# A change to a kernel

A Trainium2 kernel in Tile. Each change is traced through the code before it is run; then its result is given, and at the end why.

## The inputs

From the reference program:

~~~python
D_MODEL = 1024
BATCH = 1
SEQ = 512
DEPTH = 1
N_META = 16
NORM_EPS = 1e-6
SSM_WIDTH = D_MODEL // 2
SSM_GROUP = 16
SSM_GROUPS = SSM_WIDTH // SSM_GROUP
SSM_STATE = 64
ML_WIDTH = D_MODEL
ML_HEADS = 4
ML_HEAD_DIM = ML_WIDTH // ML_HEADS
ML_CHUNK = 64
ML_CONV = 4
ML_QKV_BLOCK = 4
PEER_HEADS = 8
PEER_NKEYS = 128
PEER_EXPERTS = PEER_NKEYS * PEER_NKEYS
PEER_TOPK = 16
PEER_QDIM = 256
PEER_HALF = PEER_QDIM // 2
PEER_TOKEN_BLOCK = 256
IN_COLS = SSM_WIDTH + 2 * ML_WIDTH + 2 * D_MODEL
kernel_name = "hybrid_s5_mlstm_peer_block"
~~~

The reference program's inputs, by name, type and shape:

~~~text
x: float32 [1, 512, 1024]
meta_tokens: float32 [16, 1024]
norm1_g: float32 [1, 1024]
w_in: float32 [1, 1024, 4608]
ssm_a_re: float32 [1, 32, 64]
ssm_a_im: float32 [1, 32, 64]
ssm_log_dt: float32 [1, 32]
ssm_b_re: float32 [1, 32, 64, 16]
ssm_b_im: float32 [1, 32, 64, 16]
ssm_c_re: float32 [1, 32, 16, 64]
ssm_c_im: float32 [1, 32, 16, 64]
ssm_d: float32 [1, 512]
ssm_w_glu: float32 [1, 512, 512]
ssm_b_glu: float32 [1, 512]
w_ssm_out: float32 [1, 512, 1024]
ml_conv_w: float32 [1, 4, 1024]
ml_conv_b: float32 [1, 1024]
ml_wq: float32 [1, 256, 4, 4]
ml_wk: float32 [1, 256, 4, 4]
ml_wv: float32 [1, 256, 4, 4]
ml_w_if: float32 [1, 3072, 8]
ml_b_if: float32 [1, 8]
ml_norm_g: float32 [1, 1024]
ml_skip: float32 [1, 1024]
w_ml_out: float32 [1, 1024, 1024]
w_out: float32 [1, 1024, 1024]
norm2_g: float32 [1, 1024]
peer_w_q: float32 [1, 1024, 2048]
peer_sub_keys: float32 [1, 8, 2, 128, 128]
peer_u: float32 [1, 16384, 1024]
peer_v: float32 [1, 16384, 1024]
final_norm_g: float32 [1024]
~~~

## The kernel

This version passes the check below. Parts that the changes do not touch are left out, as marked.

~~~python
import math
from contextlib import ExitStack
import numpy as np
import concourse.bass as bass
import concourse.tile as tile
from concourse import mybir
from concourse.masks import make_identity
from concourse._compat import with_exitstack
F32 = mybir.dt.float32
F32R = mybir.dt.float32r
BF16 = mybir.dt.bfloat16
F16 = mybir.dt.float16
I32 = mybir.dt.int32
U32 = mybir.dt.uint32
AF = mybir.ActivationFunctionType
OP = mybir.AluOpType
AX = mybir.AxisListType
PSUM = bass.MemoryType.PSUM
DRAM = bass.MemoryType.DRAM
P = 128
D = 1024
NK = D // P
# ... lines 23 to 25 left out
NT = S // P
# ... lines 27 to 30 left out
L = 8
NC_ = T // L
# ... lines 33 to 35 left out
PH = 8
NKEY = 128
TOPK = 16
NSEG = 2 * PH
NEG = -3.0e38
CNT = [TOPK // (a + 1) for a in range(TOPK)]
# ... lines 42 to 47 stand in the diff
TWO_PI = 2.0 * math.pi
MAGIC = 12582912.0
def f32(ap):
    return ap.bitcast(F32)
@with_exitstack
def tile_hybrid_block(ctx: ExitStack, tc: tile.TileContext, a: dict, out: bass.AP, dbg: dict | None = None):
    nc = tc.nc
    V, A, PE, GP, SY = nc.vector, nc.scalar, nc.tensor, nc.gpsimd, nc.sync
    def dump(name, ap):
        if dbg is not None and name in dbg:
            SY.dma_start(dbg[name], ap)
    cst = ctx.enter_context(tc.tile_pool(name="cst", bufs=1))
    dram = ctx.enter_context(tc.tile_pool(name="dram", bufs=1, space=DRAM))
    ident = cst.tile([P, P], F32, name="ident")
    make_identity(nc, ident)
    def split(hi, lo, src, eng=V):
        A.activation(hi, src, AF.Copy)
        return eng.tensor_tensor(lo, src, f32(hi), op=OP.subtract)
    def mm3(ps, lh, ll, rh, rl, first, last, pin=None):
        i_ = PE.matmul(ps, lh, rh, start=first, stop=False)
# ... lines 68 to 71 left out
    def rsqrt(o, e, t, p, pin=lambda i_: i_):
        i_ = pin(V.tensor_scalar(o.bitcast(I32), e.bitcast(I32), -0.5, float(0x5f3759df), op0=OP.mult, op1=OP.add))
        pin(V.tensor_tensor(t, o, o, op=OP.mult))
        pin(V.tensor_tensor(t, t, e, op=OP.mult))
        pin(V.tensor_scalar(p, t, 0.375, -1.25, op0=OP.mult, op1=OP.add))
        pin(V.tensor_tensor(t, t, p, op=OP.mult))
        pin(V.scalar_tensor_tensor(o, t, 1.875, o, op0=OP.add, op1=OP.mult))
        pin(V.tensor_tensor(t, o, o, op=OP.mult))
        pin(V.scalar_tensor_tensor(t, t, -0.5, e, op0=OP.mult, op1=OP.mult))
        return i_, pin(V.scalar_tensor_tensor(o, t, 1.5, o, op0=OP.add, op1=OP.mult))
    def rsqrt_cols(pool, ms, n, tag, scale=1.0, more=None, pin=lambda i_: i_):
# ... lines 83 to 85 left out
        elif scale == 1.0:
            V.tensor_scalar(e, ms, EPS, None, op0=OP.add)
        else:
            V.tensor_scalar(e, ms, scale, EPS, op0=OP.mult, op1=OP.add)
        o = pool.tile([P, n], F32, name=f"{tag}o", tag=f"{tag}o")
        t = pool.tile([P, n], F32, name=f"{tag}t", tag=f"{tag}t")
        p = pool.tile([P, n], F32, name=f"{tag}p", tag=f"{tag}p")
        rsqrt(o, e, t, p, pin)
# ... lines 94 to 100 stand in the diff
    xh, xl, blanks = front(tc, a, dbg, cst, dram, xnp, ident, h2d, xsd, gds, x0, qt01, dump, split, mm3, rsqrt, rsqrt_cols)
    peer(tc, a, out, dbg, cst, dram, xh, xl, blanks, ident, h2d, xsd, gds, x0, qt01, dump, split, mm3, rsqrt_cols)
def front(tc, a, dbg, cst, dram, xnp, ident, h2d, xsd, gds, x0, qt01, dump, split, mm3, rsqrt, rsqrt_cols):
    nc = tc.nc
    V, A, PE, GP, SY = nc.vector, nc.scalar, nc.tensor, nc.gpsimd, nc.sync
    es = ExitStack()
    with es:
        lng = es.enter_context(tc.tile_pool(name="lng", bufs=1))
        wp = es.enter_context(tc.tile_pool(name="wp", bufs=2))
        sm = es.enter_context(tc.tile_pool(name="sm", bufs=1))
# ... lines 111 to 125 left out
        def wload(src, name, nk=NK, eng=SY):
            raw = wp.tile([P, NK, P], F32, tag="wraw", name=f"{name}_w", bufs=2)
            eng.dma_start(raw[:, :nk] if len(src.shape) == 3 else raw.rearrange("p (b k) n -> p b k n", b=2), src)
            return raw
        def wblock(src, name, nk=NK, raw=None, on=None):
            if raw is None:
                raw = wload(src, name, nk)
# ... lines 133 to 135 left out
            h_ = A.activation(hi[:, :nk], raw[:, :nk], AF.Copy)
            if on is not None:
                highs.append(later(h_, on))
            i_ = tt(lo[:, :nk], raw[:, :nk], f32(hi[:, :nk]), OP.subtract, GP if nblk[0] == 2 or nblk[0] > NG + 8 else V)
            if nblk[0] > NG + 6 and blank:
                blanks.append(later(SY.dma_start(blank.pop(0), zero.unsqueeze(1).to_broadcast([P, 2, D])), i_))
# ... lines 142 to 146 left out
        def small(name, shape, src=None, eng=None, dt=F32):
            t = sm.tile(list(shape), dt, name=name)
            if src is not None:
                (eng or GP).dma_start(t, src)
            return t
        def tt(o, x, y, op, eng=V):
# ... lines 153 to 160 stand in the diff
        wu = [None] * 4
        for k in range(0, NK, 2):
            SY.dma_start(xr[k // 4][:, k % 4:k % 4 + 2], a["xt"][k // 2])
            if k < 4:
                wu[k // 2] = wload(a["w_in"][k // 2], f"wu{k // 2}", eng=A)
        par = sm.tile([P, sum(n for _, n in PAR)], F32, name="par")
        SY.dma_start(par, a["par"])
# ... lines 168 to 177 left out
        GP.memset(bif, 0.0)
        for n in range(2):
            GP.dma_start(bif[H * n:H * (n + 1)], a["b_if"][:, n:n + 1])
        phase["pool"] = p5.enter_context(tc.tile_pool(name="p5", bufs=1))
        parb = half("parb", "pD0", (P, 4, NP_, CH))
        SY.dma_start(parb.rearrange("p x q c -> p (x q c)"), a["parb"])
        b_r, b_i, c_r, c_i = (parb[:, n] for n in range(4))
        wif = half("wif", "pBr", (P, 3, NK, 4, 8))
        SY.dma_start(wif.rearrange("p n k d g -> p (n k d g)"), a["w_if"])
# ... lines 187 to 189 left out
        GP.memset(bmask, 1.0)
        GP.affine_select(bmask, bmask, pattern=[[-4, 32], [0, 4]], compare_op=OP.is_ge, fill=0.0, base=0,
                         channel_multiplier=1)
        GP.affine_select(bmask, bmask, pattern=[[4, 32], [0, 4]], compare_op=OP.is_ge, fill=0.0, base=3,
                         channel_multiplier=-1)
        def blockdiag(o, w, b0, nb, eng=GP):
            sh = [P, nb, 32, 4]
            tt(o.rearrange("p b (n d) -> p b n d", d=4), w[:, b0:b0 + nb].unsqueeze(2).to_broadcast(sh),
               bmask.unsqueeze(1).to_broadcast(sh), OP.mult, eng)
        ion = s5p[:, 5].rearrange("p q c -> p (q c)")[:, :NC_]
        GP.iota(ion, pattern=[[1, NC_]], base=0, channel_multiplier=0, allow_small_or_imprecise_dtypes=True)
        ones = small("ones", (P, 1))
        GP.memset(ones, 1.0)
# ... lines 203 to 209 left out
        for k in range(NK):
            x_, h_, l_ = (x[k // 4][:, k % 4] for x in (xr, xnh, xnl))
            xhs = A.activation(h_, x_, AF.Copy, scale=g1[:, k:k + 1])
# ... lines 213 to 219 left out
            elif k == NK - 1:
                wu[0] = wu0
                wu[1] = wblock(a["w_in"][1], "wu1", raw=wu[1], on=xhs)
        sq = half("sqt", "mix0")
        for k in range(NK):
            o = sq[:, (0, 1, 2, 3)[k] if k < 2 else 2 + k % 2]
            later(A.activation(o, xr[k // 4][:, k % 4], AF.Square), xhs)
            if k and k != 6:
                tt(sq[:, k // 7], sq[:, 2 if k == 7 else 0], o, OP.add)
# ... lines 229 to 254 left out
        V.tensor_scalar(nn, nn, MAGIC, None, op0=OP.subtract)
# ... lines 256 to 264 left out
        A.activation(m8, ar, AF.Exp, scale=float(L))
# ... lines 266 to 276 left out
        def cmul(o_r, o_i, x_r, x_i, y_r, y_i, t, eng=V):
# ... lines 278 to 317 left out
        ut = half("ut", "mix1", (P, 4, L, NC_))
# ... lines 319 to 336 left out
        V.tensor_reduce(wqk, wt4, axis=AX.X, op=OP.add)
# ... lines 338 to 348 left out
        V.tensor_scalar(r8, r8, float(L), None, op0=OP.mult)
# ... lines 350 to 353 left out
        V.tensor_scalar(nt_, nt_, MAGIC, None, op0=OP.subtract)
# ... lines 355 to 547 left out
        A.activation(et_, et_, AF.Exp, scale=-1.0)
        V.tensor_scalar(yt_, et_, 2.0, None, op0=OP.add)
# ... lines 550 to 555 left out
        V.scalar_tensor_tensor(zt_, zt_, 1.0, yt_, op0=OP.add, op1=OP.mult)
        V.tensor_scalar(xt_, xt_, 0.0, None, op0=OP.min)
# ... lines 558 to 568 left out
        V.tensor_tensor_scan(fl, rst, lf, 0.0, op0=OP.mult, op1=OP.add)
        V.tensor_tensor_scan(mr, lf, li, 0.0, op0=OP.add, op1=OP.max)
# ... lines 571 to 578 left out
        A.activation(em, mr, AF.Exp, scale=-1.0)
# ... lines 580 to 692 left out
        GP.affine_select(cmask, cmask, pattern=[[1, P]], compare_op=OP.is_ge, fill=-1.0e30, base=0,
                         channel_multiplier=-1)
# ... lines 695 to 804 left out
        def wout(c, slots):
            got = []
            for n in range(2):
                th = half(f"woh{c}{n}", slots[2 * n], (P, 4, 512), F32R)
                tl = half(f"wol{c}{n}", slots[2 * n + 1], (P, 4, 512), F32R)
                for m in range(2):
                    raw = wp.tile([P, 2, 512], F32, tag="wraw", name=f"wo{c}{n}{m}", bufs=2)
# ... lines 812 to 818 left out
        for i in range(NT):
            t = (x0, x12[:, 0], x12[:, 1], x3q[:, 0])[i]
            later(A.dma_start(t, a["x"][i * P:(i + 1) * P, :]), xhs)
            xs.append(t)
        g2, ss2 = None, []
        for c, slots in ((0, ("pA1", "pB0", "mix0", "xmt0")), (1, ("xct0", "xct1", "pA0", "pB1"))):
            wo = wout(c, slots)
            if c == 1:
                g2 = wp.tile([P, D], F32, tag="wraw", name="g2", bufs=2)
                A.dma_start(g2, a["g2"].to_broadcast([P, D]))
# ... lines 829 to 842 left out
            def query(s_, n):
                t = slice(n * S // 2, (n + 1) * S // 2)
                if n == 0:
                    qp.append(pmm(f"q{s_}"))
# ... lines 847 to 849 left out
            for i in range(NT):
# ... lines 851 to 856 left out
                if c == 0:
                    ss2.append(sm.tile([P, 2], F32, name=f"ss2{i}"))
                A.activation(sqj[:, cc], xs[i][:, cc], AF.Square, scale=1.0 / math.sqrt(D), accum_out=ss2[i][:, c:c + 1])
# ... lines 860 to 864 left out
                if i == 1:
                    xn12, xn3 = half("xn12", "pA1", (P, 2, D)), half("xn3", "pB0", (P, 2, D))
                xn = (xn12[:, 0], xn12[:, 1], xn3[:, 0])[i - 1] if i else x0
# ... lines 868 to 870 left out
                waiting.append((i, xn))
                if i < 2:
                    turned_(*waiting.pop())
            if c:
                for s_ in range(2):
                    query(s_, 0)
                    turned_(*waiting.pop(0))
                for s_ in range(2):
                    query(s_, 1)
        if dbg is not None and "h2" in dbg:
            SY.dma_start(dbg["h2"], h2d)
    return xh, xl, blanks
def peer(tc, a, out, dbg, cst, dram, xh, xl, blanks, ident, h2d, xsd, gds, x0, qt01, dump, split, mm3, rsqrt_cols):
    nc = tc.nc
    V, A, PE, GP, SY = nc.vector, nc.scalar, nc.tensor, nc.gpsimd, nc.sync
# ... lines 886 to 895 stand in the diff
    LAST = 3
    GS = 32768.0
    def tt(o, x, y, op, eng=V):
        eng.tensor_tensor(o, x, y, op=op)
    es = ExitStack()
    with es:
        pool = es.enter_context(tc.tile_pool(name="pp", bufs=1, reuse_waits="tile"))
# ... lines 903 to 909 stand in the diff
            if loop[0]:
# ... lines 911 to 936 stand in the diff
        xsi = pool.tile([P, NSIDE], I32, name="xsi")
        hsi = pool.tile([P, NSIDE], F32, name="hsi")
        xrep = qt01.rearrange("p a s -> p (a s)")
        pace = []
        rows = {}
        def after(ins, on):
# ... lines 943 to 956 stand in the diff
                    i_ = V.tensor_tensor(w0, w0, hsl, op=OP.mult)
            elif c == 0:
                i_ = V.tensor_scalar(ac0, g, w0[:, 0:1], None, op0=OP.mult)
            else:
                i_ = V.scalar_tensor_tensor(ac0, g, w0[:, c:c + 1], ac0, op0=OP.mult, op1=OP.add)
            return i_
# ... lines 963 to 965 left out
        pw = rp.enter_context(tc.tile_pool(name="pw", bufs=2, reuse_waits="tile"))
        rq = ExitStack()
        rw = rq.enter_context(tc.tile_pool(name="rq", bufs=2, reuse_waits="tile"))
        sv = [rm.tile([P, PH, 2, TOPK], F32, name=f"sv{i}") for i in range(NT)]
        si = [rm.tile([P, PH, 2, TOPK], U32, name=f"si{i}") for i in range(NT)]
        iot = rm.tile([P, P], F32, name="iot")
        GP.iota(iot, pattern=[[1, P]], base=0, channel_multiplier=0, allow_small_or_imprecise_dtypes=True)
        iob = rm.tile([P, P, 2], F16, name="iob")
# ... lines 974 to 980 stand in the diff
        tt(cpf[:, 0:1], cpf[:, 0:1], cpf[:, 1:2], OP.add)
        rk = rm.tile([P, 3, TOPK, PH], F16, name="rk")
        for n in (0, 1):
            r = 0
            x = [sum(CNT[:r]) if n == 0 else CNT[r - 1] if r else 0 for r in range(TOPK)]
            while r < (8, TOPK)[n]:
                e = r + 1
                while e < TOPK and x[e] == x[r]:
                    e += 1
                GP.memset(rk[:, n, r:e], float(x[r]))
                r = e
        V.tensor_copy(rk[:, 2], iot[:, :TOPK].unsqueeze(2).to_broadcast([P, TOPK, PH]))
        V.tensor_scalar(rk[:, 0, 8:], rk[:, 2, 8:], float(sum(CNT[:8]) - 8), None, op0=OP.add)
# ... lines 994 to 999 left out
        keys = rw.tile([P, NSEG, P], F32, name="keys", bufs=1)
        SY.dma_start(keys, a["keys"])
        lows = []
        def scores(s_):
            if s_ < 2:
                qt = qt01[:, s_]
            else:
                raw = rw.tile([P, NK, P], F32, tag="qraw", name=f"wq{s_}")
                SY.dma_start(raw, a["w_q"][s_])
                hi = rw.tile([P, NK, P], F32R, tag="qhi", name=f"wqh{s_}")
                lo = rw.tile([P, NK, P], F32R, tag="qlo", name=f"wql{s_}")
                lows.append(split(hi, lo, raw, GP))
# ... lines 1012 to 1014 left out
                qt = rw.tile([P, S], F32, tag="qt", name=f"qt{s_}")
# ... lines 1016 to 1019 left out
            for i in ((1, 0, 2, 3) if s_ % 2 else range(NT)):
                tmp = rw.tile([P, P], F32, tag="tk", name=f"tk{s_}{i}")
                top16(sv[i][:, s_ // 2, s_ % 2], si[i][:, s_ // 2, s_ % 2], sc[:, i], tmp)
        prs = {}
        def pairs_of(i, h0=0, h1=PH):
            nh, hs, n_ = h1 - h0, slice(h0, h1), f"{i}{h0}"
            if h0 == 0:
                prs[i] = [pw.tile([P, PH, TOPK], F32, tag=t, name=f"{t}{i}") for t in ("cs", "ef")]
                prs[i].append(pool.tile([P, P], F32, name="gw1") if i == 1 else w0 if i == 0 else
                              pw.tile([P, P], F32, tag="gw", name=f"gw{i}"))
                if i == 1:
                    prs[i].append(pool.tile([P, P], I32, name="ix1"))
                if i == NT - 1:
                    prs[i].append(pw.tile([P, P], F32, tag="er", name="er", bufs=1))
            cs, ef = (x[:, hs] for x in prs[i][:2])
            w = prs[i][2].rearrange("p (h k) -> p h k", h=PH)[:, hs]
            cand = pw.tile([P, nh, NCAND], F32, tag="cand", name=f"cand{n_}", bufs=1)
            v = sv[i][:, hs]
            o = r = 0
            while r < TOPK:
                if CNT[r] > 1:
                    n, sh = CNT[r], [P, nh, CNT[r]]
                    tt(cand[:, :, o:o + n], v[:, :, 0, r:r + 1].to_broadcast(sh), v[:, :, 1, :n], OP.add)
                    r += 1
                else:
                    n, sh = TOPK - r, [P, nh, TOPK - r]
                    tt(cand[:, :, o:o + n], v[:, :, 0, r:], v[:, :, 1, 0:1].to_broadcast(sh), OP.add)
                    r = TOPK
                o += n
            ky, d = (pw.tile([P, 2, TOPK, nh], F16, tag=t, name=f"{t}{n_}", bufs=1) for t in ("rky", "rkd"))
            V.tensor_copy(ky, si[i][:, hs].rearrange("p h n r -> p n r h"))
            V.tensor_copy(d[:, :, 0], ky[:, :, 0])
            tt(d[:, :, 1:], ky[:, :, 1:], ky[:, :, :TOPK - 1], OP.subtract)
            yield 2.2
            ci = pw.tile([P, nh, TOPK], U32, tag="ci", name=f"ci{n_}", bufs=1)
            for h in range(nh):
                tmp = pw.tile([P, NCAND], F32, tag="tkc", name=f"tkc{n_}{h}", bufs=1)
                top16(cs[:, h], ci[:, h], cand[:, h], tmp)
                yield 1.3
            sh = [P, TOPK, TOPK, nh]
            cf, cb = (pw.tile([P, TOPK, nh], F16, tag=t, name=f"{t}{n_}", bufs=1) for t in ("cf", "cb"))
            V.tensor_copy(cf, ci.rearrange("p h k -> p k h"))
            ge = pw.tile(sh, F16, tag="ge", name=f"ge{n_}", bufs=1)
            m = pw.tile([P, 3] + sh[1:], F16, tag="m", name=f"m{n_}", bufs=1)
            def each(x):
                return x[:, :, :nh].unsqueeze(2).to_broadcast(sh)
            def total(x):
                r = TOPK // 2
# ... lines 1068 to 1070 left out
            tt(ge, cf.unsqueeze(1).to_broadcast(sh), each(rk[:, 0]), OP.is_ge)
            tt(m[:, 0], ge, each(d[:, 0]), OP.mult)
            yield 1.3 * nh / 4
            tt(m[:, 1], ge, each(rk[:, 1]), OP.mult)
            total(m[:, 0:2].rearrange("p x r k h -> p x r (k h)"))
            yield 2.0 * nh / 4
            tt(cb, cf, m[:, 1, 0], OP.subtract)
            tt(ge, cb.unsqueeze(1).to_broadcast(sh), each(rk[:, 2]), OP.is_ge)
            tt(m[:, 2], ge, each(d[:, 1]), OP.mult)
            total(m[:, 2:3].rearrange("p x r k h -> p x r (k h)"))
            yield 2.2 * nh / 4
            k1, k2 = (m[:, x, 0].rearrange("p k h -> p h k") for x in ((0, 2) if i else (2, 0)))
            V.scalar_tensor_tensor(ef, k1, float(NKEY), k2, op0=OP.mult, op1=OP.add)
            sh = [P, nh, TOPK]
            tt(w, cs, cs[:, :, 0:1].to_broadcast(sh), OP.subtract)
            A.activation(w, w, AF.Exp)
            sm_ = pw.tile([P, nh], F32, tag="sm_", name=f"sm_{n_}")
            V.tensor_reduce(sm_, w, axis=AX.X, op=OP.add)
            V.reciprocal(sm_, sm_)
            tt(w, w, sm_.unsqueeze(2).to_broadcast(sh), OP.mult)
            if i == NT - 1:
                er = prs[i][3].rearrange("p (h k) -> p h k", h=PH)[:, hs]
# ... lines 1093 to 1105 stand in the diff
        def spread():
            p = mp.tile([P, NSIDE], F32, tag="tr", name="xsp")
            er = prs[NT - 1][3].rearrange("p (c r) -> p r c", r=P // MS)
            for r in range(P // MS):
                PE.matmul(p[MS * r:MS * (r + 1)], ident[:, P - MS:], er[:, r], start=True, stop=True)
            V.tensor_copy(xsi, p)
        def sided():
            A.activation(hsi, hsi, AF.Gelu_apprx_tanh)
            p = mp.tile([P, P // MS, NSIDE], F32, tag="tr", name="hsp")
            for r in range(P // MS):
                PE.matmul(p[P - MS:, r], ident[:, MS * r:MS * (r + 1)], hsi, start=True, stop=True)
            w = prs[NT - 1][2][P - MS:].rearrange("p (c r) -> p r c", r=P // MS)
            tt(w, w, p[P - MS:], OP.mult)
        def fetch_early(n, t):
            if n >= NSIDE:
                return fetch(n - NSIDE, t)
# ... lines 1122 to 1131 stand in the diff
        def pinned(ins):
            before = [i for i in nc.cur_bb.bb.instructions[-600:] if i.engine == ins.ins.engine and i is not ins.ins]
            for i in before[-40:]:
                tc.add_manual_dep(ins.ins, i.name, mybir.DependencyInfo(
                    mybir.DependencyClass.NoSync, mybir.DependencyReason.DATA), reason="order")
        def beside(flush=False):
            e, total = early, NSIDE + NEARLY
            while True:
# ... lines 1140 to 1146 stand in the diff
                    break
                n = min(RB, e["may"] - e["got"])
                if n > 0 and (not cols or e["columns"] % 8 == 0 and e["got"] * 8 < (e["columns"] - C0) * RB):
                    if e["got"] - e["used"] + n > NE:
                        break
# ... lines 1152 to 1173 stand in the diff
                if c % TOPK == 0:
                    heads.append([])
                for o in heads[h]:
                    tc.declare_no_dep(i_.ins, o.ins, reason="columns of one head")
                for o in heads[h - 1] if h else blanks:
                    behind(i_, o)
                heads[h].append(i_)
                behind(i_, lows[-1])
                if early["last"]:
                    tc.add_manual_dep(i_.ins, early["last"].ins.name, mybir.DependencyInfo(
# ... lines 1184 to 1186 left out
        def behind(ins, on):
            tc.add_manual_dep(ins.ins, on.ins.name, mybir.DependencyInfo(
                mybir.DependencyClass.Sync, mybir.DependencyReason.DATA), reason="gates added up")
        def gates(i, others, blocks):
            side = i == NT - 1 and P // TB - 1 in blocks
            c_ = slice(blocks[0] * TB, (blocks[-1] + 1) * TB)
            nt_, dt = c_.stop - c_.start, BF16 if side else F16
            np_ = 3 if side else 2
            ef, w = prs[i][1].rearrange("p h k -> p (h k)"), prs[i][2]
            p = mp.tile([P, 2, P], F32, tag="tr", name=f"et{i}{c_.start}")
            PE.transpose(p[:, 0], ef, ident)
            PE.transpose(p[:, 1], w, ident)
            ei = rw.tile([P, 2, P], I32, tag="ei", name=f"ei{i}{c_.start}", bufs=1)[:, :, :nt_]
            V.tensor_copy(ei[:, 0], p[:, 0, c_])
            V.tensor_scalar(ei[:, 1], ei[:, 0], NKEY - 1, None, op0=OP.bitwise_and)
            V.tensor_scalar(ei[:, 0], ei[:, 0], 7, None, op0=OP.logical_shift_right)
            eb = rw.tile([P, 2, P], F16, tag="eb", name=f"eb{i}{c_.start}", bufs=1)[:, :, :nt_]
            V.tensor_copy(eb, ei)
            wt = rw.tile([P, 2, P], F32, tag="wt", name=f"wt{i}{c_.start}", bufs=1)[:, :, :nt_]
            wb = rw.tile([P, 2, P], F16, tag="wb", name=f"wb{i}{c_.start}", bufs=1)
# ... lines 1207 to 1213 left out
            io_ = iob.unsqueeze(1).to_broadcast(sh)
            def each(x):
                return x.rearrange("p (a t) -> p a t", t=2).unsqueeze(2).to_broadcast(sh)
            for b in blocks:
                stg = rw.tile([P, NKEY, TB], F32, tag="stg", name=f"stg{i}{b}")
                for q in range(TB // 8):
                    c = slice((b - blocks[0]) * TB + q * 8, (b - blocks[0]) * TB + q * 8 + 8)
                    o1 = rw.tile(sh, dt, tag="o1", name=f"o1{i}{b}{q}")
                    o2 = rw.tile(sh, dt, tag="o2", name=f"o2{i}{b}{q}")
                    ow = rw.tile([P, 2] + sh[1:], dt, tag="ow", name=f"ow{i}{b}{q}")
# ... lines 1224 to 1226 left out
                    if side:
                        ow.append(rw.tile(sh, dt, tag="o1", name=f"o3{i}{b}{q}"))
                    for n in range(np_):
                        tt(ow[n], o2, each(wb[:, n, c]), OP.mult)
                    for h in range(2):
# ... lines 1232 to 1237 left out
                        A.activation(stg[:, :, t0:t0 + 4].rearrange("p j t -> p t j"), p, AF.Copy,
                                     scale=1.0 if side else 1.0 / GS)
                    clock[0] += 0.46 * np_
                    fill(1.35 + 0.68 * np_)
                    next(others, None)
                    next(others, None)
# ... lines 1244 to 1251 stand in the diff
        ntodo = len(todo)
        done = [0.0]
        paced = [False]
        whole = 4 * 24 + 2 * 16 * 2.75 + (NEARLY + NSIDE) * 1.3 + 6
        def fill(us):
# ... lines 1257 to 1259 left out
            while todo and (ntodo - len(todo)) * whole < done[0] * ntodo:
                j, h = todo.pop(0)
# ... lines 1262 to 1268 left out
        for s_ in range(NSEG):
            scores(s_)
            if s_ == 1:
                for r in range(P // MS):
                    SY.dma_start(xrep[MS * r:MS * (r + 1)], xsd)
# ... lines 1274 to 1278 left out
        rq.close()
        rw = rp.enter_context(tc.tile_pool(name="rw", bufs=2, reuse_waits="tile"))
        paced[0] = True
        for of in ((1, PH // 2, PH), (3,), (0,)):
# ... lines 1283 to 1292 stand in the diff
        gates(3, rest, range(P // TB - 1))
        gates(2, rest, range(P // TB))
        assert early["used"] >= NSIDE, early
        gates(3, rest, [P // TB - 1])
        for j, h in todo + [(j, h) for j in SP_[-LEFT:] for h in range(4)]:
# ... lines 1298 to 1300 left out
        for j in range(RA):
            ready(j)
        rp.close()
        vp = es.enter_context(tc.tile_pool(name="vp", bufs=2, reuse_waits="tile"))
        acc = es.enter_context(tc.tile_pool(name="acc", bufs=1, space=PSUM))
        op_ = [acc.tile([P, D], F32, name=f"o{i}") for i in range(NTD)]
        ac0 = vp.tile([P, D], F32, name="ac0", bufs=1)
        ops = []
        def products(i, j, wh, wl, vh, vl, pin=None, halves=(0, 1)):
            s_ = slice(i * P, (i + 1) * P)
            for c in halves:
                cc = slice(c * 512, (c + 1) * 512)
                last = mm3(op_[i][:, cc], wh[:, s_], wl[:, s_], vh[:, cc], vl[:, cc], j == 0, j == NKEY - 1, pin)
            return last
        fin = es.enter_context(tc.tile_pool(name="fin", bufs=1, reuse_waits="tile"))
# ... lines 1316 to 1330 stand in the diff
                    inorder(i_)
        def roots(*of):
            i, n = of[0], len(of)
            r = rsqrt_cols(fin, ss[:, 0, i:i + n], n, f"n3{i}", more=ss[:, 1, i:i + n], pin=inorder)
            return [r[:, k:k + 1] for k in range(n)]
        def scaled(i, c, rs, eng, queue):
            o = hr[i][:, cc[c]]
            if eng is A:
                tc.keep_in_program_order(A.activation(o, sq[i][:, cc[c]], AF.Copy, scale=rs))
            else:
                inorder(V.scalar_tensor_tensor(o, o, rs, gf[:, cc[c]], op0=OP.mult, op1=OP.mult))
            queue.dma_start(out[i * P:(i + 1) * P, cc[c]], o)
        due = 0
        loop[0] = True
        for j in range(NKEY):
            if j + RA < NKEY:
                ready(j + RA)
# ... lines 1348 to 1361 stand in the diff
            wh = vp.tile([P, SD], F32R, tag="wh", name=f"wh{j}", bufs=3)
            wl = vp.tile([P, SD], F32R, tag="wl", name=f"wl{j}", bufs=3)
            A.activation(wh, w, AF.Copy)
            vh = vp.tile([P, D], F32R, tag="vhi", name=f"vh{j}", bufs=3)
            vl = vp.tile([P, D], F32R, tag="vlo", name=f"vl{j}", bufs=3)
            inorder(split(vh, vl, raw))
            upto = min(j + 1, NKEY - 6) * (2 * P - NEARLY) // (NKEY - 6)
            for last in (0, 1):
                while due < (upto if last else min(due + 1, upto)):
# ... lines 1371 to 1377 stand in the diff
                    inorder(V.tensor_tensor(wl, w, f32(wh), op=OP.subtract))
            ops.append((j, wh, wl, vh, vl))
# ... lines 1380 to 1387 stand in the diff
                    sq[0] = up.tile([P, D], F32, tag="ulo", name="sq30", bufs=3)
                added(0, j - (NKEY - 4), V if j == NKEY - 3 else None)
            if j < NKEY - LAST:
                for i in range(NTD):
                    last = products(i, *ops[j])
                pace.append(last)
            elif j == NKEY - 1:
                for i in range(NTD):
                    for c in range(2):
                        for n in range(NKEY - LAST, NKEY):
# ... lines 1398 to 1401 left out
        scaled(1, 0, r1, A, SY)
        added(2, 0, V)
        scaled(1, 1, r1, A, SY)
        added(2, 1)
        scaled(0, 1, r0, A, SY)
        scaled(0, 0, r0, V, SY)
# ... lines 1408 to 1410 left out
        scaled(3, 1, r3, V, SY)
        scaled(3, 0, r3, A, A)
        scaled(2, 1, r2, V, SY)
        scaled(2, 0, r2, A, A)
def prepare(inputs):
    c = np.ascontiguousarray
    f = {k: np.asarray(v) for k, v in inputs.items()}
    def blocks(w):
        k, n = w.shape
# ... lines 1420 to 1425 stand in the diff
    d["x"] = c(f["x"][0])
    d["xt"] = c(np.concatenate([f["meta_tokens"], f["x"][0]]).T.reshape(4, 2, P, T).transpose(0, 2, 1, 3))
    d["w_in"] = blocks(f["w_in"][0])
    d["w_z"] = c(f["w_in"][0][:, 1536:2560].reshape(2, 4, P, H, DH).transpose(3, 0, 2, 1, 4))
    q = {"g1": cols(f["norm1_g"]), "a_re": pairs(f["ssm_a_re"][0]), "a_im": pairs(f["ssm_a_im"][0]),
# ... lines 1431 to 1434 left out
         "conv_w": f["ml_conv_w"][0].reshape(4, NK, P).transpose(2, 1, 0), "conv_b": cols(f["ml_conv_b"][0]),
# ... lines 1436 to 1438 left out
    q["wqkv"] = np.stack([x.reshape(NK, P, 4).transpose(1, 0, 2) for x in w], 1)
    q["wk4"] = np.repeat(w[1].reshape(NK, 32, 1, 16), 4, 2).reshape(NK, P, 16).transpose(1, 0, 2)
    d["par"] = c(np.concatenate([q[n].reshape(P, m) for n, m in PAR], 1))
    d["parb"] = c(np.concatenate([q[n].reshape(P, m) for n, m in PARB], 1))
    d["w_if"] = c(np.repeat(f["ml_w_if"][0].reshape(3, NK, 32, 1, 32), 4, 3).reshape(3, NK, P, 32)
                  .transpose(2, 0, 1, 3).reshape(P, -1))
    d["w_glu"] = blocks(f["ssm_w_glu"][0])
    d["w_ssm_out"] = blocks(f["w_ssm_out"][0])
    d["b_if"] = c(f["ml_b_if"][0].reshape(2, H).T)
    d["w_ml_out"] = blocks(f["w_ml_out"][0])
    d["w_out"] = c(f["w_out"][0].reshape(4, 2, P, 2, 512).transpose(3, 0, 2, 1, 4))
# ... lines 1450 to 1458 stand in the diff
    import concourse.bacc as bacc
    from concourse.bass_utils import run_bass_kernel_spmd
    nc = bacc.Bacc("TRN2", target_bir_lowering=False, num_devices=1)
    arrays = {f"in_{k}": v for k, v in prepare(inputs).items()}
    aps = {k[3:]: nc.dram_tensor(k, v.shape, mybir.dt.from_np(v.dtype), kind="ExternalInput").ap()
           for k, v in arrays.items()}
    out = nc.dram_tensor("out", (S, D), F32, kind="ExternalOutput").ap()
# ... lines 1466 to 1468 left out
    return r.results[0]["out"].reshape(1, S, D)
~~~

## The check

Each version is built for the chip and then run in the instruction-level simulator with its race detector on. The run must end, and the outputs must be finite and agree with the reference within bounds. A version can fail by a data race, a semaphore race, a deadlock, NaN or inf, wrong values, a read of memory that it has not written, or a refusal by the build. The simulator fills memory that was never written with NaN and refuses most reads of bytes that still belong to an earlier tile. Tile gives a tile its slot at its first write; tiles of one tag take their slots in the order in which the code first writes them, while other ready work may be reordered; a deadlock over slots is found when the kernel is built.

## Change 1, to the kernel above

~~~diff
--- before.py
+++ after.py
@@ -42,6 +42,7 @@
 NCAND = sum(CNT)
 TB = 32
 MS = TB
+JB = 8
 PAR = (("g1", 8), ("a_re", 16), ("a_im", 16), ("log_dt", 16), ("b_glu", 4), ("conv_w", 32), ("conv_b", 8),
        ("mnorm_g", 8), ("skip", 8), ("ssm_d", 4), ("wqkv", 96), ("wk4", 128))
 PARB = (("b_re", 256), ("b_im", 256), ("c_re", 256), ("c_im", 256))
@@ -94,7 +95,7 @@
         return o
     h2d = dram.tile([S, D], F32, name="h2d")
     xsd = dram.tile([MS, D], F32, name="xsd")
-    gds = dram.tile([P // TB, P, NKEY, TB], F32, name="gds")
+    gds = dram.tile([P, NKEY // JB, P // TB, JB, TB], F32, name="gds")
     x0 = cst.tile([P, D], F32, name="x0")
     qt01 = cst.tile([P, 2, S], F32, name="qt01")
     xnp = ctx.enter_context(tc.tile_pool(name="xnp", bufs=4))
@@ -153,8 +154,7 @@
             return eng.tensor_tensor(o, x, y, op=op)
         zero = qt01.rearrange("p a s -> p (a s)")
         blanks = []
-        blank = [gds[b, 64 * n:64 * n + 64].rearrange("(q r) j t -> (q r j t)", q=64)
-                 .rearrange("(p c d) -> p c d", p=P, d=D) for b in range(P // TB) for n in range(2)]
+        blank = [x for x in gds.rearrange("i g b j t -> (i g b j t)").rearrange("(n p c d) -> n p c d", n=8, p=P, d=D)]
         p5 = ExitStack()
         xr = [half(f"xr{j}", f"x{'cm'[j]}t0") for j in range(2)]
         g1 = small("g1", (P, NK), a["par"][:, :NK], A)
@@ -886,10 +886,10 @@
     NTD = NT - 1
     SD = NTD * P
     SDH = SD - MS
-    JB = 8
     RA = 6
-    NSP = 102
-    SP_ = [j for j in range(NKEY) if j * NSP // NKEY != (j - 1) * NSP // NKEY]
+    NSP = 44
+    SPP = [k for k in range(NKEY // 2) if k * NSP // (NKEY // 2) != (k - 1) * NSP // (NKEY // 2)]
+    SP_ = [2 * k + n for k in SPP for n in range(2)]
     NEARLY = 25
     NSIDE = MS * P // P
     LEFT = 10
@@ -903,7 +903,7 @@
         up = es.enter_context(tc.tile_pool(name="up", bufs=2, reuse_waits="tile"))
         hps = es.enter_context(tc.tile_pool(name="hps", bufs=2, space=PSUM))
         gd = dram.tile([2 * P // TB, P, NKEY, TB], F32, name="gd")
-        ad = dram.tile([len(SP_), P, SDH], F32, name="ad")
+        ad = dram.tile([NSP, P, 2, SDH], F32, name="ad")
         acts = {}
         loop = [False]
         def inorder(ins):
@@ -911,26 +911,38 @@
                 tc.keep_in_program_order(ins)
             return ins
         clock = [0.0]
+        uraw, pairs_ = {}, {}
+        def act_of(j):
+            k, n = divmod(j, 2)
+            if k not in pairs_:
+                pairs_[k] = up.tile([P, 2, SDH], F32, tag="act", name=f"act{k}", bufs=5)
+            return (pairs_.pop(k) if n else pairs_[k])[:, n]
         def load(j, eng):
-            raw = up.tile([P, NK, P], F32, tag="uraw", name=f"u{j}", bufs=3)
-            SY.dma_start(raw, a["ut"][j])
+            k, n = divmod(j, 2)
+            if k not in uraw:
+                uraw[k] = up.tile([P, 2, NK, P], F32, tag="uraw", name=f"u{k}", bufs=2)
+                SY.dma_start(uraw[k], a["ut"][k])
+            raw = (uraw.pop(k) if n else uraw[k])[:, n]
             hi = up.tile([P, NK, P], F32R, tag="uhi", name=f"uh{j}", bufs=3)
             lo = up.tile([P, NK, P], F32R, tag="ulo", name=f"ul{j}", bufs=3)
             inorder(split(hi, lo, raw, eng))
             return hi, lo
         def hidden(j, k0=0, k1=NK, eng=V):
             if k0 == 0:
-                acts[j] = *load(j, eng), hps.tile([P, SDH], F32, tag="h", name=f"h{j}")
+                acts[j] = *load(j, eng), hps.tile([P, D // 2], F32, tag="h", name=f"h{j}")[:, :SDH]
             hi, lo, p = acts[j]
             clock[0] += (k1 - k0) * 0.48
             for k in range(k0, k1):
                 mm3(p, hi[:, k], lo[:, k], xh[k // 4][:, k % 4, P:P + SDH], xl[k // 4][:, k % 4, P:P + SDH],
                     k == 0, k == NK - 1)
             if k1 == NK:
-                acts[j] = up.tile([P, SDH], F32, tag="act", name=f"act{j}", bufs=RA + 3)
+                whole_ = pairs_.get(j // 2)
+                acts[j] = act_of(j)
                 A.activation(acts[j], p, AF.Gelu_apprx_tanh)
                 if j in SP_:
-                    SY.dma_start(ad[SP_.index(j)], acts.pop(j))
+                    acts.pop(j)
+                    if j % 2:
+                        SY.dma_start(ad[SPP.index(j // 2)], whole_)
         e0 = pool.tile([P, P], I32, name="e0")
         w0 = pool.tile([P, P], F32, name="w0")
         hsl = pool.tile([P, P], F32, name="hsl")
@@ -943,14 +955,25 @@
             if on is not None:
                 tc.add_manual_dep(ins.ins, on.ins.name, mybir.DependencyInfo(
                     mybir.DependencyClass.Sync, mybir.DependencyReason.SCHED_ONLY), reason="pace of the gathers")
+        def placed(x, k):
+            ei = pw.tile([P, P], I32, tag="ei", name=f"ei{k}", bufs=1)
+            ej = pw.tile([P, P], F32, tag="ej", name=f"ej{k}", bufs=1)
+            V.tensor_copy(ei, x)
+            V.tensor_scalar(ei, ei, P - 1, None, op0=OP.bitwise_and)
+            V.tensor_copy(ej, ei)
+            V.tensor_copy(ei, x)
+            tt(x, x, ej, OP.add)
+            V.tensor_scalar(ei, ei, 7, 1, op0=OP.logical_shift_right, op1=OP.bitwise_and)
+            V.tensor_copy(ej, ei)
+            V.scalar_tensor_tensor(x, ej, float(1 - P), x, op0=OP.mult, op1=OP.add)
         def fetch(s_, t):
             rows[s_], c = t, s_ % P
             return GP.indirect_dma_start(out=t, out_offset=None, in_=a["u"] if s_ < P else a["v"],
                                          in_offset=bass.IndirectOffsetOnAxis(ap=e0[:, c:c + 1], axis=0))
-        def use(s_, jk):
+        def use(s_):
             g, c = rows.pop(s_), s_ % P
             if s_ < P:
-                i_ = V.scalar_tensor_tensor(jk, g, 1.0, x0, op0=OP.mult, op1=OP.mult, accum_out=hsl[:, c:c + 1])
+                i_ = V.scalar_tensor_tensor(g, g, 1.0, x0, op0=OP.mult, op1=OP.mult, accum_out=hsl[:, c:c + 1])
                 if s_ == P - 1:
                     inorder(i_)
                     A.activation(hsl, hsl, AF.Gelu_apprx_tanh)
@@ -974,7 +997,7 @@
         V.tensor_copy(iob, iot.unsqueeze(2).to_broadcast([P, P, 2]))
         cpi = rm.tile([P, 2], I32, name="cpi")
         GP.iota(cpi, pattern=[[0, 2]], base=0, channel_multiplier=1)
-        V.tensor_scalar(cpi[:, 0:1], cpi[:, 0:1], 5, 19, op0=OP.logical_shift_right, op1=OP.logical_shift_left)
+        V.tensor_scalar(cpi[:, 0:1], cpi[:, 0:1], 5, 8, op0=OP.logical_shift_right, op1=OP.logical_shift_left)
         V.tensor_scalar(cpi[:, 1:2], cpi[:, 1:2], TB - 1, None, op0=OP.bitwise_and)
         cpf = rm.tile([P, 2], F32, name="cpf")
         V.tensor_copy(cpf, cpi)
@@ -1093,13 +1116,18 @@
                 V.scalar_tensor_tensor(er, k2, float(NKEY), k1, op0=OP.mult, op1=OP.add)
             if i == 1:
                 ix = prs[i][3].rearrange("p (h k) -> p h k", h=PH)[:, hs]
-                V.tensor_scalar(ef, ef, float(TB), cpf[:, 0:1], op0=OP.mult, op1=OP.add)
+                off = pw.tile([P, nh, TOPK], F32, tag="off", name=f"off{n_}", bufs=1)
+                V.tensor_copy(ix, ef)
+                V.tensor_scalar(ix, ix, JB - 1, None, op0=OP.bitwise_and)
+                V.tensor_copy(off, ix)
+                V.tensor_scalar(ef, ef, float(P), cpf[:, 0:1], op0=OP.mult, op1=OP.add)
+                V.scalar_tensor_tensor(ef, off, float(TB - P), ef, op0=OP.mult, op1=OP.add)
                 V.tensor_copy(ix, ef)
                 cols.extend((prs[i][3], prs[i][2], c) for c in range(h0 * TOPK, h1 * TOPK))
             yield 2.0
         cols = []
         RB = 5
-        NE = 7
+        NE = 6
         C0 = 32
         LAG = 16.0
         early = dict(t=8.0, columns=0, due=[], got=0, used=0, may=0, jk=None, last=None)
@@ -1122,10 +1150,11 @@
             rows["s", n] = t
             return GP.indirect_dma_start(out=t, out_offset=None, in_=a["u"],
                                          in_offset=bass.IndirectOffsetOnAxis(ap=xsi[:, n:n + 1], axis=0))
-        def use_early(n, jk):
+        def use_early(n):
             if n >= NSIDE:
-                return pinned(use(n - NSIDE, jk))
-            pinned(V.scalar_tensor_tensor(jk, rows.pop(("s", n)), 1.0, xrep, op0=OP.mult, op1=OP.mult,
+                return pinned(use(n - NSIDE))
+            g = rows.pop(("s", n))
+            pinned(V.scalar_tensor_tensor(g, g, 1.0, xrep, op0=OP.mult, op1=OP.mult,
                                           accum_out=hsi[:, n:n + 1]))
             if n == NSIDE - 1:
                 sided()
@@ -1140,7 +1169,7 @@
                 t = 1e9 if flush else clock[0]
                 while e["due"] and e["due"][0] <= t:
                     e["due"].pop(0)
-                    use_early(e["used"], e["jk"])
+                    use_early(e["used"])
                     done[0] += 1.3
                     e["used"] += 1
                 if e["t"] > t or not cols and e["got"] == total:
@@ -1152,22 +1181,24 @@
                     for n in range(e["got"], e["got"] + n):
                         k = n % NE
                         if k < 4:
-                            r = up.tile([P, D], F32, tag="vraw", name=f"ge{n}", bufs=4)
+                            if k % 2 == 0:
+                                e["two"] = up.tile([P, 2, D], F32, tag="vraw", name=f"ge{n}", bufs=2)
+                            r = e["two"][:, k % 2]
                         else:
                             r = rw.tile([P, D], F32, tag=f"early{k}", name=f"ge{n}", bufs=1)
                         e["last"] = tc.keep_in_program_order(fetch_early(n, r))
-                        e["t"] += 1.6
+                        e["t"] += 1.4
                         e["due"].append(e["t"] + LAG + 3.0 * (n % RB))
                         e["got"] += 1
                 elif cols:
                     scatter(1)
-                    e["t"] += 2.2 if e["columns"] % TOPK else 5.0
+                    e["t"] += 2.0 if e["columns"] % TOPK else 4.5
                 else:
                     break
         def scatter(n):
             early["columns"] += len(cols[:n])
             for ix, wt, c in cols[:n]:
-                i_ = GP.indirect_dma_start(out=gds.rearrange("b i j t -> (b i j t)").unsqueeze(1),
+                i_ = GP.indirect_dma_start(out=gds.rearrange("i g b j t -> (i g b j t)").unsqueeze(1),
                                            out_offset=bass.IndirectOffsetOnAxis(ap=ix[:, c:c + 1], axis=0),
                                            in_=wt[:, c:c + 1], in_offset=None, compute_op=OP.add)
                 h = c // TOPK
@@ -1244,8 +1275,9 @@
                 SY.dma_start(gd[(i - 2) * (P // TB) + b], stg)
         def ready(j):
             if j in SP_:
-                acts[j] = up.tile([P, SDH], F32, tag="act", name=f"acl{j}", bufs=RA + 3)
-                SY.dma_start(acts[j], ad[SP_.index(j)])
+                acts[j] = act_of(j)
+                if j % 2 == 0:
+                    SY.dma_start(pairs_[j // 2], ad[SPP.index(j // 2)])
             else:
                 hidden(j)
         todo = [(j, h) for j in SP_[:-LEFT] for h in range(4)]
@@ -1283,10 +1315,12 @@
             for _ in filled(*of):
                 pass
             if of == (3,):
+                placed(prs[NT - 1][3], 3)
                 spread()
-                early["jk"] = rw.tile([P, D], BF16, name="jke", bufs=1)
+                early["jk"] = True
                 early["may"] = NSIDE
             if of == (0,):
+                placed(prs[0][1].rearrange("p h k -> p (h k)"), 0)
                 V.tensor_copy(e0, prs[0][1].rearrange("p h k -> p (h k)"))
                 early["may"] = NSIDE + NEARLY
         rest = beside_gates()
@@ -1316,15 +1350,20 @@
         gf = qt01.rearrange("p a s -> p (a s)")
         hr, sq = [None] * NT, [None] * NT
         cc = [slice(c * 512, (c + 1) * 512) for c in range(2)]
-        jq = fin.tile([P, D // 2], BF16, name="jq")
+        jq = []
         ss = fin.tile([P, 2, NT], F32, name="ss3")
         def added(i, c, eng=None):
             y, x = hr[i][:, cc[c]], op_[i - 1] if i else ac0
             if sq[i] is None:
-                sq[i] = up.tile([P, D], F32, tag="vraw", name=f"sq3{i}", bufs=4)
+                two = up.tile([P, 2, D], F32, tag="vraw", name=f"sq3{i}", bufs=2)
+                sq[i] = two[:, 0]
+                if i == 1:
+                    sq[2] = two[:, 1]
             inorder(V.tensor_tensor(y, x[:, cc[c]], y, op=OP.add))
+            if not jq:
+                jq.append(hps.tile([P, D // 2], F32, tag="h", name="jq"))
             tc.keep_in_program_order(
-                A.activation(jq, y, AF.Square, scale=1.0 / math.sqrt(D), accum_out=ss[:, c, i:i + 1]))
+                A.activation(jq[0], y, AF.Square, scale=1.0 / math.sqrt(D), accum_out=ss[:, c, i:i + 1]))
             if eng is not None:
                 i_ = eng.tensor_tensor(sq[i][:, cc[c]], y, gf[:, cc[c]], op=OP.mult)
                 if eng is V:
@@ -1348,14 +1387,16 @@
             if j % JB == 0:
                 gin = vp.tile([P, SD // TB, JB, TB], F32, tag="gin", name=f"gi{j}")
                 nb = P // TB
-                i_ = SY.dma_start(gin[:, :nb], gds[:, :, j:j + JB].rearrange("b i j t -> i b j t"))
+                i_ = SY.dma_start(gin[:, :nb], gds[:, j // JB])
                 for o in heads[-1]:
                     behind(i_, o)
                 tc.keep_in_program_order(i_)
                 SY.dma_start(gin[:, nb:], gd[:, :, j:j + JB].rearrange("b i j t -> i b j t"))
             w = vp.tile([P, SD], F32, tag="w", name=f"w{j}", bufs=3)
-            raw = up.tile([P, D], F32, tag="vraw", name=f"v{j}", bufs=4)
-            SY.dma_start(raw, a["v"][j * P:(j + 1) * P])
+            if j % 2 == 0:
+                vraw = up.tile([P, 2, D], F32, tag="vraw", name=f"v{j}", bufs=2)
+                SY.dma_start(vraw, a["v"][j * P:(j + 2) * P].rearrange("(p n) d -> p n d", n=2))
+            raw = vraw[:, j % 2]
             inorder(V.tensor_tensor(w[:, :SDH].rearrange("p (b t) -> p b t", t=TB), gin[:, :SDH // TB, j % JB],
                                     acts.pop(j).rearrange("p (b t) -> p b t", t=TB), op=OP.mult))
             A.copy(w[:, SDH:], gin[:, SDH // TB, j % JB])
@@ -1371,7 +1412,7 @@
                     n = NEARLY + due
                     due += 1
                     fetch(n, vp.tile([P, D], F32, tag="gt", name=f"g{n}", bufs=7))
-                    inorder(use(n, vp.tile([P, D], BF16, tag="jk", name=f"jk{n}", bufs=1)))
+                    inorder(use(n))
                     if not last:
                         break
                 if not last:
@@ -1380,8 +1421,9 @@
             if j == NKEY - 6:
                 after(SY.dma_start(gf, a["gf"].to_broadcast([P, D])), pace[NKEY - 10])
                 for i in range(NT):
-                    hr[i] = up.tile([P, NK, P], F32, tag=("uraw", "uraw", "uraw", "ulo")[i], name=f"hr{i}", bufs=3) \
-                        .rearrange("p k n -> p (k n)")
+                    if i % 2 == 0:
+                        two = up.tile([P, 2, NK, P], F32, tag="uraw", name=f"hr{i}", bufs=2)
+                    hr[i] = two[:, i % 2].rearrange("p k n -> p (k n)")
                     after(SY.dma_start(hr[i], h2d[i * P:(i + 1) * P]), pace[NKEY - 10 + i])
             if j in (NKEY - 4, NKEY - 3):
                 if sq[0] is None:
@@ -1420,6 +1462,8 @@
         return c(w.reshape(k // P, P, n // P, P).transpose(2, 1, 0, 3))
     def cols(v):
         return c(v.reshape(-1, P).T)
+    def rows(w):
+        return c(w.reshape(NKEY, NKEY // 2, 2, D).transpose(1, 0, 2, 3).reshape(-1, D))
     def pairs(v):
         return c(v.reshape(NP_, 2, 64, -1).transpose(1, 2, 0, 3).reshape(P, NP_, -1))
     d = {}
@@ -1450,9 +1494,9 @@
     d["g2"] = c(f["norm2_g"].reshape(1, D))
     d["w_q"] = blocks(f["peer_w_q"][0])
     d["keys"] = c(f["peer_sub_keys"][0].reshape(NSEG, NKEY, P).transpose(2, 0, 1))
-    d["u"] = c(f["peer_u"][0].reshape(NKEY, NKEY, D).transpose(1, 0, 2).reshape(-1, D))
-    d["ut"] = c(f["peer_u"][0].reshape(NKEY, NKEY, NK, P).transpose(1, 3, 2, 0))
-    d["v"] = c(f["peer_v"][0].reshape(NKEY, NKEY, D).transpose(1, 0, 2).reshape(-1, D))
+    d["u"] = rows(f["peer_u"][0])
+    d["ut"] = c(f["peer_u"][0].reshape(NKEY, NKEY // 2, 2, NK, P).transpose(1, 4, 2, 3, 0))
+    d["v"] = rows(f["peer_v"][0])
     d["gf"] = c(f["final_norm_g"].reshape(1, D))
     return d
 def kernel(**inputs):
~~~

### Trace

**Step 1. Hunks in order.**
- `JB = 8` moves to module level. `gds` becomes `[P, 16, 4, 8, 32]`. `blank` is eight slices of the flattened `gds`.
- `NSP = 44` pairs; `SPP`, `SP_` are redefined. `ad` is `[44, P, 2, SDH]`.
- `load`, `hidden`, `act_of`: tags `uraw` (2 × 8 KiB) and `act` (5 pairs); the `h` PSUM tile is a sliced bank.
- `placed` is new (pool `pw`, tags `ei`, `ej`). `use` writes in place.
- `cpi` shift is 8; tag `off`; new scatter index. `NE = 6`; `vraw` pairs in `beside`; pacing numbers.
- `ready` loads pairs. `jq` goes to PSUM; `sq`, `hr` take pairs. `gin`, `vraw` loads change.
- `prepare`: `u`, `ut`, `v` get a new row order.

**Step 2. Blanking of `gds`.** The flat size is 128·16·4·8·32 = 2^21. With n=8, p=128, d=1024, c is 2, so each slice is `[P, 2, D]`, the shape of the zero broadcast. There were 4·2 = 8 slices before, so `blank.pop(0)` meets the same count. The list is now made by iterating an access pattern rather than indexing it. Whether iteration ends cleanly is builder behaviour that nothing printed decides, so it stays a small residue.

**Step 3. Scatter index.** Layout (i,g,b,jj,t): strides 16384, 1024, 256, 32, 1. For `i == 1`, `ef` = k1·128 + k2. `ix` receives it as I32, `& 7` gives jj, and `off` holds jj. Then `ef`·128 = i·16384 + g·1024 + jj·128, and `float(TB - P)` = −96 turns jj·128 into jj·32. `cpi[:, 0:1]` is (p>>5)<<8 = b·256, summed with p&31. Example i=3, j=13, p=70: 49152+1664+512+6−480 = 50854; directly 49152+1024+512+160+6 = 50854. The maximum is below 2^21, under the 2^24 the vector engine holds exactly according to the Trainium skill's VectorE page. `off` is written before it is read, and both halves (h0 = 0 and 4) compute their own.

**Step 4. Reading it back.** `gds[:, j // JB]` is `[P, 4, 8, 32]`, matching `gin[:, :nb]`. Is the load ordered after the scatters? `behind(i_, o)` over `heads[-1]` still adds Sync edges, and `behind(i_, o)` from `heads[h - 1]` chains the heads. Closed by those two lines; the first head waits on `blanks`.

**Step 5. Row order and `placed`.** `rows` gives row = (j//2)·256 + 2i + (j&1). For tile 0 the choice `(2, 0)` makes `ef` = j·128 + i; `er` is `k2·NKEY + k1`, the same form. In `placed`, `ej` = i, `ei` is reloaded from the unmodified `x`, then x becomes j·128 + 2i, then n = (x>>7)&1, and x − 127n. For j=5, i=9: 640+18−127 = 531; the target is 2·256+18+1 = 531. Shift followed by and are both integer operations on I32, and the add is on F32. `placed(prs[NT - 1][3], 3)` precedes `spread()`, and the other precedes the copy into `e0`. `gates(3)` reads `prs[i][1]`, not `er`, so the rewrite does not disturb it. `ei` and `ej` are written before reads.

**Step 6. `ut` and `v`.** `ut` is (64, P, 2, NK, i), so `a["ut"][k]` fits `[P, 2, NK, P]`, and `[:, n]` is key 2k+n. The `v` load takes rows 256k to 256k+255 as (p n): partition i, half n. For j=0 and 1 it is `vraw[:, 0]` and `[:, 1]`; for j=126 rows 16128 to 16383, the end. Both halves agree with `w`'s partition i.

**Step 7. Activation pairs.** `SPP`: k=0 is taken (0 against −1), k=63 yields 43, so 44 entries, matching `ad`. In `hidden`, j=2k: `whole_` is None, `act_of` creates the pair, the first half is written, and no DMA is issued. j=2k+1: `whole_` is the pair, `act_of` pops it, the second half is written, and the whole pair is stored. No unwritten half is stored. `SP_[-LEFT:]` has ten entries, five whole pairs.
In `ready`, even j creates the pair and loads both halves; odd j takes the second. Live pairs: at loop j=0, pairs 0 to 2 exist and `ready(6)` opens pair 3, four against five slots; at j=60, pairs 30 to 33. The count does not exhaust the slots.

**Step 8. `uraw` and `vraw` in the main loop.** Pair m needs pair m−2 released, whose readers are the splits of earlier keys. No circular wait arises. At j=122 `ready(127)` has been called already, so two `hr` pairs take the two `uraw` slots. `sq[1]` and `sq[2]` share one `vraw` pair; were `added(2,...)` first, `sq[2]` would be replaced, but `added(2, 0, V)` follows `scaled(1, 0, ...)`, which needs `sq[1]`. `sq[3]` takes the other pair; `sq[0]` stays on `ulo`.

**Step 9. Early gathers: can a fetch wait on a use emitted later?** `NE = 6`, `RB = 5`. First batch 0..4. The second needs used ≥ 4: rows 5..9, k=5,0,1,2,3; pairs (0,1) and (2,3) are spent. The third needs used ≥ 9: rows 10..14. Row 14 opens a pair in the slot of (8,9), while use 9 may not yet be emitted. So fetch 14 waits on a later vector instruction. Is there a cycle? Use 9 needs fetch 9 and, by `pinned`, earlier vector instructions; the scatters emitted between depend on `early["last"]`, but no printed vector instruction before use 9 reads a scatter result. Fetches are kept in order among GpSimd work; other ready work may go first. No printed edge returns to fetch 14. Lines 1262 to 1268 are left out, so this remains the thinnest place.

**Step 10. The assertion `early["used"] >= NSIDE`.** 32 rows take seven batches. A cycle is eight scatters (about 18.5) plus 5·1.4. Starting near 95, the last use falls near 275 on `clock`. Seventy-eight hidden keys at 3.84 give 300, about 285 by that point, plus about 26 from seven gate blocks: near 310. It holds with a modest margin.

**Step 11. In-place uses and PSUM junk.** `scalar_tensor_tensor(g, g, 1.0, x0, ...)` reads and writes the same elements at the same addresses, with no shifted overlap. `jq` is F32 on ScalarE, a 4-byte PSUM write, which the Trainium skill's PSUM page permits. It takes an `h` bank after the last `hidden`; the acc tiles use the other six banks, so no bank is shared with matmul. Its successive writes are all on ScalarE, where Tile adds the waits between them, and nobody reads them.

**Step 12. Space.** Pool `up`: uraw 12288→16384, act 12672→14080, vraw unchanged: +5504 bytes. Against it, `early6` 4096 and `jke` 2048 go in `rw`, `jk` 2048 in `vp`, `jq` 1024 in `fin`; `pw` gains about 1280. During `rq` the growth is near 6.8 KiB, with no total that can be formed from the print.

**Step 13. Weighing.** Index arithmetic, pair lifetimes and orderings all close. The riskiest new access is the gather into the third-generation `vraw` pair; it closes on the line `if e["got"] - e["used"] + n > NE` together with the release by the remaining use, which no printed edge makes circular. A slot deadlock, then space, are the residual risks. A pass is forecast.

Verdict before the run: it passes the check (chance of passing: 75 in 100).

### Result

The version passed the check. It also gave the right result on a Trainium2 chip.

## Why change 1 passed

A near version read memory that it had not written, or went out of bounds:

~~~text
RuntimeError: Attempt to read data for sbuf tensor sq33_16672 (id: 2150) accessed memory that's potentially conflicting with
  - v126_16561 (line 1397, id: 2135)
~~~

From that version to this one:

~~~diff
--- before.py
+++ after.py
@@ -1356,8 +1356,8 @@
             y, x = hr[i][:, cc[c]], op_[i - 1] if i else ac0
             if sq[i] is None:
-                if i != 2:
-                    sq3 = up.tile([P, 2, D], F32, tag="vraw", name=f"sq3{i}", bufs=2)
-                    sq[i] = sq3[:, 0]
-                    sq[2] = sq3[:, 1]
+                two = up.tile([P, 2, D], F32, tag="vraw", name=f"sq3{i}", bufs=2)
+                sq[i] = two[:, 0]
+                if i == 1:
+                    sq[2] = two[:, 1]
             inorder(V.tensor_tensor(y, x[:, cc[c]], y, op=OP.add))
             if not jq:
~~~

The place most easily broken is the tail's packing of `sq[1]` and `sq[2]` into one `vraw` pair. `two = up.tile([P, 2, D], F32, tag="vraw", ...)` has two slots. `sq31` follows `v124` and `sq33` follows `v126`.

`added(2, 0, V)` fills the first column half of `sq[2]`, in the second plane of `sq31`. `scaled(2, 0, r2, A, A)` later reads it. Between them the name must stay put, and `if i == 1: sq[2] = two[:, 1]` ensures it: the call for i = 3 binds only `sq[3]`.

The near version ran `sq[2] = sq3[:, 1]` for every i other than 2 that opened a tile, so i = 3 moved `sq[2]` to the second plane of `sq33`. Nothing had written there; the bytes were still `v126`'s. The message names exactly `sq33` and `v126`. The reader is likely `scaled(2, 0, r2, A, A)`; the call that opens `sq33` is in left-out lines, likely those just after `scaled(0, 0, r0, V, SY)`.

The deciding rule, that the simulator refuses most reads of bytes still belonging to an earlier tile, comes from the stated check and the message. The kernel before the change gave each i its own `sq3{i}` tile, so no rebinding could occur. The version's chip run was also right; no chip run of the near version is shown.

The trace in hindsight. Step 8 decided it: "`sq[1]` and `sq[2]` share one `vraw` pair" and "`sq[3]` takes the other pair" are what the code does, though it tested `added(2,...)` coming first, not a rebinding at i = 3. No step's conclusion proved false, but two figures are off. Step 12's growth of 5504 + 1280 = 6784 bytes is about 6.6 KiB, not 6.8. Step 10's 18.5 for eight scatters holds only for every second group, since the 4.5 falls once in sixteen columns and the other group takes 16.

The run settles the doubts of steps 2 (iterating the access pattern), 9 (fetch 14 opening a slot before use 9 is emitted), 10 (the assertion) and 12 (space). Step 10's "Starting near 95" was a guess; its pacing and step 9's rest partly on left-out lines. In step 13 the `NE` guard alone does not cover use 9; the missing cycle does.

To carry over. When separate tiles are packed as planes of one tile and reached through Python names, follow each name from its write to its last read and check that no later allocation rebinds it to a plane nobody wrote.
